# A change to a kernel

A Trainium2 kernel in Tile. Each change is traced through the code before it is run; then its result is given, and at the end why.

## The inputs

From the reference program:

~~~python
D_MODEL = 1024
BATCH = 1
SEQ = 512
DEPTH = 2
CTX_LEN = 256
GRID_W = 64
EPS = 1e-6
HEAD_DIM = 64
N_Q_HEADS = 8
N_KV_HEADS = 2
Q_PER_KV = N_Q_HEADS // N_KV_HEADS
AXIS_DIM = HEAD_DIM // 2
ROPE_THETA = 10000.0
Q_BLOCK = 128
ATTN_WIDTH = N_Q_HEADS * HEAD_DIM
KV_WIDTH = N_KV_HEADS * HEAD_DIM
GMLP_GROUPS = 8
GMLP_GROUP_DIM = 64
GMLP_WIDTH = GMLP_GROUPS * GMLP_GROUP_DIM
GMLP_CHUNK = 128
MIX_IN_WIDTH = ATTN_WIDTH + 2 * KV_WIDTH + 2 * GMLP_WIDTH
MIX_SPLITS = (ATTN_WIDTH, ATTN_WIDTH + KV_WIDTH, ATTN_WIDTH + 2 * KV_WIDTH,
              ATTN_WIDTH + 2 * KV_WIDTH + GMLP_WIDTH)
MIX_OUT_WIDTH = ATTN_WIDTH + GMLP_WIDTH
S5_GROUPS = 32
S5_GROUP_DIM = 16
S5_STATE = 64
S5_WIDTH = S5_GROUPS * S5_GROUP_DIM
N_EXPERT_GROUPS = 4
EXPERTS_PER_GROUP = 8
N_EXPERTS = N_EXPERT_GROUPS * EXPERTS_PER_GROUP
TOP_K_INNER = 2
EXPERT_HIDDEN = 512
MOE_BLOCK = 256
kernel_name = 'hybrid_flow_gqa_gmlp_s5_hmoe'
~~~

The reference program's inputs, by name, type and shape:

~~~text
x: float32 [1, 512, 1024]
c: float32 [1, 1024]
ctx: float32 [1, 256, 1024]
c_ctx: float32 [1024]
w_mod: float32 [2, 1024, 6144]
b_mod: float32 [2, 6144]
norm_mix_g: float32 [2, 1024]
norm_ffn_g: float32 [2, 1024]
mix_w_in: float32 [1, 1024, 1792]
mix_w_out: float32 [1, 1024, 1024]
q_norm_g: float32 [1, 64]
k_norm_g: float32 [1, 64]
gmlp_norm_g: float32 [1, 512]
gmlp_w_spatial: float32 [1, 8, 128, 128]
gmlp_b_spatial: float32 [1, 8, 128]
s5_w_in: float32 [1, 1024, 512]
s5_a_re: float32 [1, 2, 32, 64]
s5_a_im: float32 [1, 2, 32, 64]
s5_log_dt: float32 [1, 2, 32]
s5_b_re: float32 [1, 2, 32, 64, 16]
s5_b_im: float32 [1, 2, 32, 64, 16]
s5_c_re: float32 [1, 2, 32, 16, 64]
s5_c_im: float32 [1, 2, 32, 16, 64]
s5_d: float32 [1, 512]
s5_w_glu: float32 [1, 512, 512]
s5_b_glu: float32 [1, 512]
s5_w_out: float32 [1, 512, 1024]
moe_w_group: float32 [2, 1024, 4]
moe_b_group: float32 [2, 4]
moe_w_router: float32 [2, 1024, 32]
moe_b_router: float32 [2, 32]
moe_w1: float32 [2, 32, 1024, 512]
moe_w3: float32 [2, 32, 1024, 512]
moe_w2: float32 [2, 32, 512, 1024]
final_norm_g: float32 [1024]
~~~

## The kernel

This version passes the check below. Parts that the changes do not touch are left out, as marked.

~~~python
from contextlib import ExitStack
import numpy as np
import concourse.bass as bass
import concourse.tile as tile
from concourse import mybir
from concourse._compat import with_exitstack
F32 = mybir.dt.float32
I32 = mybir.dt.int32
BF16 = mybir.dt.bfloat16
AF = mybir.ActivationFunctionType
OP = mybir.AluOpType
AX = mybir.AxisListType
PSUM = bass.MemoryType.PSUM
DRAM = bass.MemoryType.DRAM
D = 1024
KD = 8
SEQ = 512
CTX = 256
NT = 6
NCT = 2
EPS = 1e-6
NW = 5
def _constants():
    c = {}
    c["ident"] = np.eye(128, dtype=np.float32)
    r = np.arange(128)
    s2 = np.zeros((128, 2), np.float32)
    for i in range(2):
        s2[r % 32 == i, i] = 1.0
    c["s2"] = s2
    c["tri"] = (r[:, None] < r[None, :]).astype(np.float32)
    c["slot"] = np.tile((r % 64).astype(np.float32)[None], (128, 1))
    tok = r[:, None] + 128 * np.arange(NT)[None]
    c["tok"] = (tok + 1).astype(np.float32)
    row = np.repeat(np.arange(SEQ // 64), 64).astype(np.float32)
    col = np.tile(np.arange(64), SEQ // 64).astype(np.float32)
    inv = np.power(np.float32(10000.0), -np.arange(0, 32, 2, dtype=np.float32) / np.float32(32))
    ar, ac = row[:, None] * inv[None], col[:, None] * inv[None]
    cos = np.concatenate([np.cos(ar), np.cos(ar), np.cos(ac), np.cos(ac)], axis=1)
    sin = np.concatenate([-np.sin(ar), np.sin(ar), -np.sin(ac), np.sin(ac)], axis=1)
    for name, t in (("cos", cos), ("sin", sin)):
        c[name] = t.reshape(4, 128, 64).transpose(1, 0, 2).reshape(128, 256)
    z = np.zeros((128, 352), np.float32)
    z[:, 112:240] = np.eye(128)
    c["shift"] = z
    sel = np.zeros((128, 128), np.float32)
    sel[np.arange(16), 112 + np.arange(16)] = 1.0
    c["selp"] = sel
    dm = np.zeros((128, 16), np.float32)
    dm[np.arange(16), np.arange(16)] = 1.0
    c["dmask"] = dm
    c["half"] = (r >= 64).astype(np.float32)[:, None]
    c["far"] = (200000.0 + 4.0 * r).astype(np.float32)[:, None]
    c["g2"] = np.tile(np.array([4.0 - i for i in range(4)], np.float32)[None], (128, 1))
    c["e2"] = np.tile(np.array([8.0 - i for i in range(8)], np.float32)[None], (128, 1))
    offs, parts, at = {}, [], 0
    for k, v in c.items():
        v = np.ascontiguousarray(v, dtype=np.float32)
        offs[k] = (at, v.shape[1])
        at += v.shape[1]
        parts.append(v)
    bsel = np.zeros((12, 12, 32), np.float32)
    for i in range(12):
        bsel[i, i] = 1.0
    base = np.repeat(np.arange(1024, dtype=np.float32)[:, None], 128, axis=1)
    arrays = {"cpack": np.concatenate(parts, axis=1), "bsel": bsel.reshape(12, 384), "rankbase": base}
    return arrays, offs
_CONSTS, _COFF = _constants()
class Kernel:
    def __init__(self, tc, ctx, args):
        self.tc, self.nc, self.ctx = tc, tc.nc, ctx
        for k, v in args.items():
            setattr(self, k, v)
        self.wpool = ctx.enter_context(tc.tile_pool(name="wpool", bufs=NW))
        self.const = ctx.enter_context(tc.tile_pool(name="const", bufs=1))
        self.sm = ctx.enter_context(tc.tile_pool(name="sm", bufs=2))
        self.psA = ctx.enter_context(tc.tile_pool(name="psA", bufs=4, space=PSUM))
        self.psB = ctx.enter_context(tc.tile_pool(name="psB", bufs=2, space=PSUM))
        self.dram = ctx.enter_context(tc.tile_pool(name="dram", bufs=1, space=DRAM))
        self.evac_n = 0
    def pa(self, shape, name="pa"):
        t = self.psA.tile([128, 512], F32, name=name, tag="A")
        n = 1
        for s in shape[1:]:
            n *= s
        v = t[:shape[0], :n]
        if len(shape) == 3:
            v = v.rearrange("p (a b) -> p a b", a=shape[1])
        return v
    def pb(self, name="pb"):
        return self.psB.tile([128, 2, 512], F32, name=name, tag="B")
    def wload(self, src, shape, name="W"):
        w = self.wpool.tile([128, 4096], F32, name=name, tag="W")
        n = 1
        for s in shape:
            n *= s
        v = w[:, :n].rearrange("p (a b) -> p a b", a=shape[0])
        self.nc.sync.dma_start(v, src)
        return v
    def evac(self, out, in_):
        self.evac_n += 1
        if self.evac_n % 2:
            self.nc.vector.tensor_copy(out, in_)
        else:
            self.nc.scalar.copy(out, in_)
    def rsqrt(self, ss, n, scale, name="rs"):
        nc, sm = self.nc, self.sm
        v = sm.tile([128, n], F32, name=name + "v", tag="rsv", bufs=1)
        nc.vector.tensor_scalar(v, ss, scale, EPS, op0=OP.mult, op1=OP.add)
        i = sm.tile([128, n], I32, name=name + "i", tag="rsi", bufs=1)
        nc.vector.tensor_single_scalar(i, v.bitcast(I32), 1, op=OP.arith_shift_right)
        j = sm.tile([128, n], I32, name=name + "j", tag="rsj", bufs=1)
        nc.vector.tensor_scalar(j, i, -1.0, 1597463007.0, op0=OP.mult, op1=OP.add)
        y = sm.tile([128, n], F32, name=name + "y", tag="rsy", bufs=2)
        t = sm.tile([128, n], F32, name=name + "t", tag="rst", bufs=1)
        src = j.bitcast(F32)
        for _ in range(3):
            nc.vector.tensor_mul(t, src, src)
# ... lines 119 to 122 left out
    def rows_T(self, rows, nrows, n, name):
        nc = self.nc
        a = self.sm.tile([nrows * n, 128], F32, name=name + "r", tag="rowsT")
        nc.gpsimd.dma_start(a, rows)
        p = self.pa([128, nrows * n], name="prow")
        nc.tensor.transpose(p, a, self.ident[:nrows * n, :nrows * n])
        t = self.const.tile([128, nrows * n], F32, name=name)
        nc.vector.tensor_copy(t, p)
        return t
    def bcast(self, col, name="pbc"):
        p = self.pb(name)
        for kf in range(KD):
            self.nc.tensor.transpose(p[:, kf // 4, (kf % 4) * 128:(kf % 4 + 1) * 128],
                                     col[:, kf:kf + 1].to_broadcast([128, 128]), self.ident)
        return p
    def setup(self):
        nc, const = self.nc, self.const
        cp = const.tile([128, _CONSTS["cpack"].shape[1]], F32, name="cpack")
        nc.scalar.dma_start(cp, self.cpack)
        self.c = {k: cp[:, a:a + n] for k, (a, n) in _COFF.items()}
        self.ident = self.c["ident"]
        self.tri16 = const.tile([128, 128], BF16, name="tri16")
        nc.vector.tensor_copy(self.tri16, self.c["tri"])
        self.ones16 = const.tile([128, 128], BF16, name="ones16")
        nc.vector.memset(self.ones16, 1.0)
        self.bselt = const.tile([12, 384], F32, name="bselt")
        nc.scalar.dma_start(self.bselt, self.bsel)
        self.X = const.tile([128, NT, D], F32, name="X")
        cc = self.sm.tile([16, 128], F32, name="cc")
# ... lines 152 to 158 left out
        self.sc = const.tile([128, KD, 32], F32, name="sc")
# ... lines 160 to 162 left out
        for l in range(2):
            b = const.tile([12, 512], F32, name=f"bm{l}")
            nc.scalar.dma_start(b, self.in_b_mod[l].rearrange("(a n) -> a n", n=512))
            self.bm.append(b)
            self.M.append(const.tile([128, 6, KD, 2], F32, name=f"M{l}"))
# ... lines 168 to 171 left out
    def adaln_load(self, l, i):
        return self.wload(self.in_w_mod[l][:, i * 512:(i + 1) * 512].rearrange("(k p) n -> p k n", p=128),
                          (KD, 512))
    def adaln_piece(self, l, i, w):
# ... lines 176 to 182 left out
        s = self.sm.tile([128, 512], F32, name="adp", tag="adp")
# ... lines 184 to 190 left out
    def stats(self, tiles):
        nc = self.nc
        n = len(tiles)
        ss = self.sm.tile([128, n], F32, name="ss")
        for i, t in enumerate(tiles):
            junk = self.pb("junk")
            nc.scalar.activation(junk.rearrange("p a n -> p (a n)"), self.X[:, t], AF.Square,
                                 accum_out=ss[:, i:i + 1])
        return self.rsqrt(ss, n, 1.0 / D)
    def scale1(self, l, v, g, name):
        t = self.const.tile([128, KD, 2], F32, name=name)
        self.nc.vector.scalar_tensor_tensor(t, self.M[l][:, v], 1.0, g[:, :, None].to_broadcast([128, KD, 2]),
                                            op0=OP.add, op1=OP.mult)
        return t
    def modulated_T(self, l, hT, rs, pool):
        nc = self.nc
        A = self.scale1(l, 1, self.gmix[l], f"Amix{l}")
        for cond, tiles in ((1, range(NCT)), (0, range(NCT, NT))):
            xh = []
            for t in tiles:
                h = pool.tile([128, D], F32, name="xh", tag="xh")
# ... lines 212 to 227 left out
    def brow(self, pool, src, n, name):
        t = pool.tile([128, n], F32, name=name)
        self.nc.gpsimd.dma_start(t, bass.AP(tensor=src.tensor, offset=src.offset, ap=[[0, 128], [1, n]]))
        return t
    def rope_tables(self, pool, g, scale, name):
# ... lines 233 to 236 left out
        cg = pool.tile([128, 4, 64], F32, name=name + "c")
        sg = pool.tile([128, 4, 64], F32, name=name + "s")
# ... lines 239 to 247 left out
    def qk_norm(self, raw, H, tabs, pool, name):
        nc = self.nc
        gb, cg, sg = tabs
        ss = self.sm.tile([128, NT * H], F32, name=name + "ss")
        for t in range(NT):
            sq = pool.tile([128, H, 64], F32, name="sq", tag="sq", bufs=2)
# ... lines 254 to 256 left out
        for t in range(NT):
# ... lines 258 to 263 left out
            b = pool.tile([128, H, 64], F32, name="rb", tag="rb", bufs=2)
# ... lines 265 to 271 left out
            nc.vector.tensor_add(x, x, b)
    def proj(self, hT, w, t, n):
        p = self.pa([128, 512], name="pj")
        for k in range(KD):
            self.nc.tensor.matmul(p[:, :n], hT[:, k, t * 128:(t + 1) * 128], w[:, k], start=(k == 0),
                                  stop=(k == KD - 1))
        return p[:, :n]
    def mixer0(self, bg):
# ... lines 280 to 282 left out
        with tc.tile_pool(name="mx", bufs=1) as pool:
            kT = pool.tile([128, 2, NT * 128], F32, name="kT")
            V = pool.tile([128, NT, 128], F32, name="V")
            vg = pool.tile([128, NT, 512], F32, name="vg")
            qraw = pool.tile([128, NT, 8, 64], F32, name="qraw")
            rs = self.stats(range(NT))
            with tc.tile_pool(name="hTp", bufs=1) as hp_, ExitStack() as es:
                hT = hp_.tile([128, KD, NT * 128], F32, name="hT")
                with tc.tile_pool(name="xhp", bufs=4) as xp:
                    self.modulated_T(0, hT, rs, xp)
                p2 = es.enter_context(tc.tile_pool(name="mx2", bufs=1))
                lng = self.brow(p2, self.in_gmlp_norm_g[0], 512, "lng")
                kraw = p2.tile([128, NT, 2, 64], F32, name="kraw")
                kt = self.rope_tables(p2, self.in_k_norm_g[0], 1.0, "kt")
                qt = self.rope_tables(p2, self.in_q_norm_g[0], 0.125, "qt")
                W = self.wload(wi[:, :, 512:768], (KD, 256))
# ... lines 299 to 302 left out
                W = self.wload(wi[:, :, 0:512], (KD, 512))
# ... lines 304 to 308 left out
                W = self.wload(wi[:, :, 1280:1792], (KD, 512))
                mv = self.sm.tile([128, NT, 2], F32, name="mv")
                for t in range(NT):
                    p = self.proj(hT, W, t, 512)
                    nc.scalar.activation(vg[:, t], p, AF.Gelu_apprx_tanh)
                    st = self.sm.tile([128, 6], F32, name="bst")
# ... lines 315 to 321 left out
                for t in range(NT):
# ... lines 323 to 325 left out
                    ksw = p2.tile([128, 2, 64], F32, name="ksw", tag="sq", bufs=2)
# ... lines 327 to 330 left out
                wspT = p2.tile([128, 8, 128], F32, name="wspT")
# ... lines 332 to 341 left out
                W = self.wload(wi[:, :, 768:1280], (KD, 512))
                for t in range(NT):
                    p = self.proj(hT, W, t, 512)
                    u = p2.tile([128, 512], F32, name="u", tag="sq", bufs=2)
                    nc.scalar.activation(u, p, AF.Gelu_apprx_tanh)
                    nc.gpsimd.tensor_mul(vg[:, t], vg[:, t], u)
            WO = [self.wload(wo[:, :, n * 512:(n + 1) * 512], (KD, 512), name="WO") for n in range(2)]
            with tc.tile_pool(name="mx3", bufs=1) as p3:
                G = {}
                qTs = []
                for i in range(2):
                    qTs.append(p3.tile([128, 8, 128], F32, name=f"qT{i}"))
                    nc.gpsimd.memset(qTs[i], 0.0)
                order = [2, 3, 4, 5, 0, 1]
                for it, t in enumerate(order):
# ... lines 357 to 369 left out
                    rsum = self.sm.tile([128, 8], F32, name="rsum")
                    for h in range(8):
                        kv = h // 4
                        ks = kT[:, 0 if h % 2 == kv else 1]
                        S = self.pb("S")
# ... lines 375 to 382 left out
                        nm = self.sm.tile([128, 1], F32, name="nm", bufs=3)
                        nc.vector.tensor_reduce(nm, sv, axis=AX.XY, op=OP.max, negate=True)
                        P = p3.tile([128, NT * 128], F32, name="P", tag="P", bufs=3)
                        nc.scalar.activation(P[:, :nk * 128].rearrange("p (a n) -> p a n", a=sv.shape[1]), sv, AF.Exp,
                                             bias=nm, accum_out=rsum[:, h:h + 1])
                        PT = p3.tile([128, NT, 128], F32, name="PT", tag="PT", bufs=2)
# ... lines 389 to 399 left out
                    rinv = self.sm.tile([128, 8], F32, name="rinv")
                    nc.vector.reciprocal(rinv, rsum)
                    o = p3.tile([128, 8, 64], F32, name="o", tag="o", bufs=2)
                    nc.vector.tensor_mul(o, ops, rinv[:, :, None].to_broadcast([128, 8, 64]))
                    catT = p3.tile([128, KD, 128], F32, name="catT", tag="catT", bufs=2)
# ... lines 405 to 417 left out
    def bvec(self, pool, l, v, cond, name, bufs=1):
        p = self.bcast(self.M[l][:, v, :, cond])
        t = pool.tile([128, D], F32, name=name, tag=name, bufs=bufs)
        self.evac(t.rearrange("p (a n) -> p a n", a=2), p)
        return t
    def out_proj(self, t, catT, nk, WO, G):
        nc = self.nc
        for n in range(2):
            p = self.pa([128, 512], name="py")
            for k in range(nk):
                nc.tensor.matmul(p, catT[:, k], WO[n][:, k], start=(k == 0), stop=(k == nk - 1))
            y = self.sm.tile([128, 512], F32, name="yg", tag="adp")
            nc.vector.tensor_mul(y, p, G[:, n * 512:(n + 1) * 512])
            nc.gpsimd.tensor_add(self.X[:, t, n * 512:(n + 1) * 512], self.X[:, t, n * 512:(n + 1) * 512], y)
    def ffn_in(self, l, tiles, pool, fD, lg):
# ... lines 433 to 435 left out
        wr = pool.tile([128, KD, 36], F32, name="wr")
        nc.gpsimd.dma_start(wr[:, :, 0:4], self.in_moe_w_group[l].rearrange("(p k) n -> p k n", k=KD))
        nc.gpsimd.dma_start(wr[:, :, 4:36], self.in_moe_w_router[l].rearrange("(p k) n -> p k n", k=KD))
        br = pool.tile([128, 36], F32, name="br")
        for src, a, n in ((self.in_moe_b_group[l], 0, 4), (self.in_moe_b_router[l], 4, 32)):
            nc.gpsimd.dma_start(br[:, a:a + n], bass.AP(tensor=src.tensor, offset=src.offset, ap=[[0, 128], [1, n]]))
        A = self.scale1(l, 4, self.gffn[l], f"Affn{l}")
        vec = {}
        for t in sorted(tiles, key=lambda t: (t < NCT, t)):
            i = t - t0
            cond = 1 if t < NCT else 0
            if cond not in vec:
                p = self.bcast(A[:, :, cond])
                a = pool.tile([128, D], F32, name="ffA", tag="ffA", bufs=1)
# ... lines 450 to 453 left out
            f = pool.tile([128, D], F32, name="f", tag="f", bufs=2)
# ... lines 455 to 458 left out
            fT = pool.tile([128, 2, 512], F32, name="fT", tag="fT", bufs=2)
# ... lines 460 to 468 left out
    def first_max(self, pool, v, n, pref, name):
        nc = self.nc
        nt = v.shape[1]
        m = pool.tile([128, nt], F32, name=name + "m")
        nc.vector.tensor_reduce(m, v, axis=AX.X, op=OP.max)
        e = pool.tile([128, nt, n], F32, name=name + "e")
        nc.vector.tensor_tensor(e, v, m[:, :, None].to_broadcast([128, nt, n]), op=OP.is_equal)
        nc.vector.tensor_mul(e, e, pref[:, None, :].to_broadcast([128, nt, n]))
        q = pool.tile([128, nt], F32, name=name + "q")
        nc.vector.tensor_reduce(q, e, axis=AX.X, op=OP.max)
        nc.vector.tensor_tensor(e, e, q[:, :, None].to_broadcast([128, nt, n]), op=OP.is_equal)
        return m, e
    def route(self, lg, nt, pool, keep):
        nc = self.nc
        T = nt * 128
        gl = lg[:, :, 0:4]
        el = lg[:, :, 4:36].rearrange("p t (g e) -> p t g e", g=4)
        gm, gh = self.first_max(pool, gl, 4, self.c["g2"], "rg")
        gd = pool.tile([128, nt, 4], F32, name="gd")
        nc.vector.tensor_sub(gd, gl, gm[:, :, None].to_broadcast([128, nt, 4]))
        tmp = pool.tile([128, nt, 4, 8], F32, name="rtmp")
        nc.vector.tensor_mul(tmp, el, gh[:, :, :, None].to_broadcast([128, nt, 4, 8]))
        sel = pool.tile([128, nt, 8], F32, name="sel")
        nc.vector.tensor_reduce(sel, tmp.rearrange("p t g e -> p t e g"), axis=AX.X, op=OP.add)
        m1, h1 = self.first_max(pool, sel, 8, self.c["e2"], "r1")
        nc.vector.scalar_tensor_tensor(sel, h1, -3.0e38, sel, op0=OP.mult, op1=OP.add)
        m2, h2 = self.first_max(pool, sel, 8, self.c["e2"], "r2")
        dm = pool.tile([128, nt], F32, name="dm")
        nc.vector.tensor_sub(dm, m2, m1)
        nc.scalar.activation(gd, gd, AF.Exp)
        nc.scalar.activation(dm, dm, AF.Exp)
        oh = pool.tile([128, 2, nt, 32], F32, name="oh")
        for k, h in enumerate((h1, h2)):
            nc.vector.tensor_mul(oh[:, k].rearrange("p t (g e) -> p t g e", g=4),
                                 gh[:, :, :, None].to_broadcast([128, nt, 4, 8]),
                                 h[:, :, None, :].to_broadcast([128, nt, 4, 8]))
        ohs = pool.tile([128, nt, 32], BF16, name="ohs")
        nc.vector.tensor_add(ohs, oh[:, 0], oh[:, 1])
        p1 = self.pa([128, nt, 32])
        nc.tensor.matmul(p1, self.tri16, ohs, start=True, stop=True)
        p2 = self.pa([128, nt, 32])
        nc.tensor.matmul(p2, self.ones16, ohs, start=True, stop=True)
        cum = pool.tile([128, nt + 1, 32], F32, name="cum")
        nc.vector.memset(cum[:, 0], 0.0)
        for t in range(nt):
            nc.vector.tensor_add(cum[:, t + 1], cum[:, t], p2[:, t])
        cnt = keep.tile([128, 32], I32, name="cnt")
        nc.vector.tensor_copy(cnt, cum[:, nt])
        rank = pool.tile([128, nt, 32], F32, name="rank")
        nc.vector.tensor_add(rank, p1, cum[:, :nt])
        rk = keep.tile([128, 2, nt], F32, name="rk")
        for k in range(2):
            rt = pool.tile([128, nt, 32], F32, name="rt")
            nc.vector.tensor_mul(rt, rank, oh[:, k])
            nc.vector.tensor_reduce(rk[:, k], rt, axis=AX.X, op=OP.add)
        wk = pool.tile([128, 2, nt], F32, name="wk")
        gs = pool.tile([128, nt], F32, name="gs")
        nc.vector.tensor_reduce(gs, gd, axis=AX.X, op=OP.add)
        g2 = pool.tile([128, nt], F32, name="gs2")
        nc.vector.scalar_tensor_tensor(g2, dm, 1.0, gs, op0=OP.add, op1=OP.mult)
        nc.vector.reciprocal(wk[:, 0], g2)
        nc.vector.tensor_mul(wk[:, 1], wk[:, 0], dm)
        R = keep.tile([128, 2, nt, 32, 2], F32, name="R")
        tokc = self.c["tok"]
        for k in range(2):
            tk = pool.tile([128, nt], F32, name="tk")
            nc.vector.tensor_scalar(tk, tokc[:, :nt], float(k * T), None, op0=OP.add)
            nc.vector.tensor_mul(R[:, k, :, :, 0], oh[:, k], tk[:, :, None].to_broadcast([128, nt, 32]))
            nc.gpsimd.tensor_mul(R[:, k, :, :, 1], oh[:, k], wk[:, k][:, :, None].to_broadcast([128, nt, 32]))
        return cnt, rk, R
    def slot_table(self, pool, rk, R, nt, base, experts, name):
        nc = self.nc
        T = nt * 128
        e0, ne = experts
        p = self.pa([128, 2 * ne], name="ptab")
        for k in range(2):
            r = pool.tile([128, nt], F32, name=name + "r", tag="tbr", bufs=2)
            if isinstance(base, float):
                nc.vector.tensor_scalar(r, rk[:, k], base, None, op0=OP.subtract)
            else:
                nc.vector.tensor_scalar(r, rk[:, k], base, None, op0=OP.subtract)
            a = pool.tile([128, nt, 128], F32, name=name + "a", tag="tba", bufs=2)
            nc.vector.tensor_tensor(a, self.c["slot"][:, None, :].to_broadcast([128, nt, 128]),
                                    r[:, :, None].to_broadcast([128, nt, 128]), op=OP.is_equal)
            for t in range(nt):
                nc.tensor.matmul(p, a[:, t], R[:, k, t, e0:e0 + ne].rearrange("p e c -> p (e c)"),
                                 start=(k == 0 and t == 0), stop=(k == 1 and t == nt - 1))
        tab = pool.tile([128, ne, 2], F32, name=name + "t", tag=name + "t")
        nc.vector.tensor_copy(tab.rearrange("p e c -> p (e c)"), p)
        v = tab[:, :, 0]
        em = pool.tile([128, ne], F32, name=name + "em", tag="tbem")
        nc.vector.tensor_scalar(em, v, 0.0, self.c["far"], op0=OP.is_equal, op1=OP.mult)
        k2 = pool.tile([128, ne], F32, name=name + "k2", tag="tbk2")
        nc.vector.tensor_scalar(k2, v, float(T), 2.0 * T, op0=OP.is_gt, op1=OP.mult)
        z = pool.tile([128, ne], F32, name=name + "z", tag="tbz")
        nc.vector.tensor_scalar(z, v, 1.0, 2.0, op0=OP.subtract, op1=OP.mult)
        nc.vector.scalar_tensor_tensor(z, z, self.c["half"], em, op0=OP.add, op1=OP.add)
        si = pool.tile([128, ne], I32, name=name + "s", tag=name + "s")
        nc.vector.tensor_copy(si, z)
        gi = pool.tile([128, ne], I32, name=name + "g", tag=name + "g")
        nc.vector.tensor_sub(gi, z, k2)
        return gi, si, tab[:, :, 1]
    def expert_block(self, pool, W, gi, si, wt, T, fD, yD):
        nc = self.nc
        W1, W3, W2 = W
        xg = self.xgs[self.xgn % len(self.xgs)]
        self.xgn += 1
        nc.gpsimd.indirect_dma_start(out=xg, out_offset=None, in_=fD,
                                     in_offset=bass.IndirectOffsetOnAxis(ap=gi, axis=0),
                                     bounds_check=2 * T - 1, oob_is_err=False)
        p = self.pa([128, 4, 128], name="pxT")
        for j in range(4):
            nc.tensor.transpose(p[:, j], xg[:, j * 128:(j + 1) * 128], self.ident)
        xT = pool.tile([128, 4, 128], F32, name="xT", tag="xT", bufs=2)
        nc.vector.tensor_copy(xT, p)
        ph = self.pb("ph")
        for w, Wx in enumerate((W1, W3)):
            for k in range(KD):
                lhs = xT[:, k % 4, (k // 4) * 64:(k // 4) * 64 + 64]
                for n in range(2):
                    nc.tensor.matmul(ph[64 * n:64 * n + 64, w, :256], lhs, Wx[:, k, n * 256:(n + 1) * 256],
                                     start=(k == 0), stop=(k == KD - 1), tile_position=(0, 64 * n))
        h = pool.tile([128, 256], F32, name="h", tag="h", bufs=2)
        nc.scalar.activation(h, ph[:, 0, :256], AF.Silu)
        nc.vector.tensor_mul(h, h, ph[:, 1, :256])
        p = self.pa([128, 2, 128], name="phT")
        for q in range(2):
            nc.tensor.transpose(p[:, q], h[:, q * 128:(q + 1) * 128], self.ident)
        hT = pool.tile([128, 2, 128], F32, name="hT", tag="hT", bufs=2)
        nc.vector.tensor_copy(hT, p)
        py = self.pa([128, 512], name="py")
        for k in range(4):
            lhs = hT[:, k % 2, (k // 2) * 64:(k // 2) * 64 + 64]
            for n in range(2):
                nc.tensor.matmul(py[64 * n:64 * n + 64], lhs, W2[:, k, n * 512:(n + 1) * 512],
                                 start=(k == 0), stop=(k == 3), tile_position=(0, 64 * n))
        y = pool.tile([128, 512], F32, name="y", tag="y", bufs=3)
        nc.vector.tensor_scalar(y, py, wt, None, op0=OP.mult)
        nc.gpsimd.indirect_dma_start(out=yD, out_offset=bass.IndirectOffsetOnAxis(ap=si, axis=0), in_=y,
                                     in_offset=None, bounds_check=4 * T - 1, oob_is_err=False)
    def moe(self, l, tiles):
        nc, tc = self.nc, self.tc
        nt = len(tiles)
        T = nt * 128
        w13 = [self.in_moe_w1[l], self.in_moe_w3[l]]
        w2 = self.in_moe_w2[l]
        fD = self.dram.tile([2 * T, 512], F32, name=f"fD{l}")
        yD = self.dram.tile([4 * T, 512], F32, name=f"yD{l}")
        with tc.tile_pool(name="moe", bufs=1) as pool:
            self.xgs = [pool.tile([128, 512], F32, name=f"xg{i}") for i in range(3)]
            self.xgn = 0
            for x in self.xgs:
                nc.gpsimd.memset(x, 0.0)
            lg = pool.tile([128, nt, 36], F32, name="lg")
            with tc.tile_pool(name="moef", bufs=1) as fp:
                self.ffn_in(l, tiles, fp, fD, lg)
            with tc.tile_pool(name="moer", bufs=1) as rp:
                cnt, rk, R = self.route(lg, nt, rp, pool)
            tabs = [self.slot_table(pool, rk, R, nt, 64.0 * b, (0, 32), f"tb{b}") for b in range(2)]
            def load(e):
                w = [self.wload(x[e].rearrange("(k p) n -> p k n", p=128), (KD, 512)) for x in w13]
                w.append(self.wload(w2[e].rearrange("(k p) n -> p k n", p=128), (4, 1024)))
                return w
            for e in range(32):
                W = load(e)
                gi, si, wt = tabs[0]
                self.expert_block(pool, W, gi[:, e:e + 1], si[:, e:e + 1], wt[:, e:e + 1], T, fD, yD)
                n = nc.values_load(cnt[0:1, e:e + 1], min_val=0, max_val=T)
                with tc.If(n > 64):
                    gi, si, wt = tabs[1]
                    self.expert_block(pool, W, gi[:, e:e + 1], si[:, e:e + 1], wt[:, e:e + 1], T, fD, yD)
                    with tc.If(n > 128):
                        with tc.For_i(128, n, 64) as i:
                            bt = pool.tile([128, 1], F32, name="bt")
                            nc.gpsimd.dma_start(bt, self.rankbase[bass.ds(i, 1), :].rearrange("o p -> p o"))
                            g, s, w = self.slot_table(pool, rk, R, nt, bt, (e, 1), "tbx")
                            self.expert_block(pool, W, g, s, w, T, fD, yD)
            for t in tiles:
                cond = 1 if t < NCT else 0
                i = t - tiles[0]
                G = self.bvec(pool, l, 5, cond, "gate5", bufs=1)
                ys = []
                for k in range(2):
                    y = pool.tile([128, D], F32, name="yk", tag="yk", bufs=4)
                    nc.gpsimd.dma_start(y, yD[(k * T + i * 128) * 2:(k * T + i * 128 + 128) * 2].rearrange("(p h) n -> p (h n)", h=2))
                    ys.append(y)
                nc.vector.tensor_add(ys[0], ys[0], ys[1])
                nc.vector.tensor_mul(ys[0], ys[0], G)
                nc.gpsimd.tensor_add(self.X[:, t], self.X[:, t], ys[0])
    def exp32(self, pool, x, P, n, name):
        nc = self.nc
        t = {k: pool.tile([P, n], F32, name=name + k) for k in ("x", "k", "r", "q", "s")}
        ki = pool.tile([P, n], I32, name=name + "ki")
        k1 = pool.tile([P, n], I32, name=name + "k1")
        v = nc.vector
        v.tensor_scalar(t["x"], x, -170.0, 88.0, op0=OP.max, op1=OP.min)
        v.tensor_scalar(ki, t["x"], 1.4426950408889634, None, op0=OP.mult)
        v.tensor_copy(t["k"], ki)
        v.scalar_tensor_tensor(t["r"], t["k"], -0.693359375, t["x"], op0=OP.mult, op1=OP.add)
        v.scalar_tensor_tensor(t["r"], t["k"], 2.12194440e-4, t["r"], op0=OP.mult, op1=OP.add)
        f = 1.0
        cs = []
        for i in range(1, 12):
            f *= i
            cs.append(1.0 / f)
        v.tensor_scalar(t["q"], t["r"], cs[-1], None, op0=OP.mult)
        for c in cs[-2::-1]:
            v.scalar_tensor_tensor(t["q"], t["q"], c, t["r"], op0=OP.add, op1=OP.mult)
        v.tensor_scalar(t["q"], t["q"], 1.0, None, op0=OP.add)
        v.tensor_single_scalar(k1, ki, 1, op=OP.arith_shift_right)
        v.tensor_copy(t["s"], k1)
        v.tensor_sub(t["k"], t["k"], t["s"])
        for part in ("s", "k"):
            v.tensor_scalar(ki, t[part], 127.0, 8388608.0, op0=OP.add, op1=OP.mult)
            v.tensor_mul(t["q"], t["q"], ki.bitcast(F32))
        return t["q"]
    def wrap(self, pool, th, n, name):
        v = self.nc.vector
        ki = pool.tile([128, n], I32, name=name + "ki")
        k = pool.tile([128, n], F32, name=name + "k")
        r = pool.tile([128, n], F32, name=name + "r")
# ... lines 690 to 700 left out
    def cmul(self, o, a, b, t, eng=None):
        v = eng or self.nc.vector
        v.tensor_mul(t[0], a[0], b[0])
        v.tensor_mul(t[1], a[1], b[1])
        v.tensor_sub(t[0], t[0], t[1])
        v.tensor_mul(t[1], a[0], b[1])
        v.tensor_mul(o[1], a[1], b[0])
        v.tensor_add(o[1], o[1], t[1])
        v.tensor_copy(o[0], t[0])
    def s5_params(self, pool):
# ... lines 711 to 713 left out
        for nm in ("Bbr", "Bbi", "Cr", "Ci"):
            out[nm] = pool.tile([128, 32, 16], F32, name=nm)
        for nm in ("LEr", "LEi", "LPr", "LPi"):
            out[nm] = pool.tile([128, 32, 8], F32, name=nm)
        for nm in ("R8", "c8", "s8"):
            out[nm] = pool.tile([128, 32], F32, name=nm)
        with tc.tile_pool(name="s5t", bufs=1) as tp:
            rows = tp.tile([32, 3, 128], F32, name="rows")
            nc.gpsimd.dma_start(rows[:, 0], self.in_s5_a_re[0].rearrange("d (a g) n -> (d a) (g n)", g=2))
            nc.gpsimd.dma_start(rows[:, 1], self.in_s5_a_im[0].rearrange("d (a g) n -> (d a) (g n)", g=2))
            ldt = tp.tile([32, 2], F32, name="ldt")
# ... lines 725 to 730 left out
            prm = tp.tile([128, 3, 32], F32, name="prm")
# ... lines 732 to 735 left out
            T = {k: tp.tile([128, 32], F32, name="s5" + k) for k in
# ... lines 737 to 760 left out
            pw = [tp.tile([128, 9, 32], F32, name=f"pw{i}") for i in range(2)]
# ... lines 762 to 792 left out
            for nm, (src, pick) in raw.items():
                t = tp.tile([32, 2048], F32, name="bc", tag="bc", bufs=2)
# ... lines 795 to 805 left out
                else:
                    o = tp.tile([128, 32, 16], F32, name="raw" + nm)
# ... lines 808 to 815 left out
            tmp = tp.tile([128, 32, 16], F32, name="btmp")
# ... lines 817 to 823 left out
    def unit_square(self, c, s, t):
        v = self.nc.vector
        v.tensor_mul(t[0], c, c)
        v.tensor_mul(t[1], s, s)
        v.scalar_tensor_tensor(s, s, 2.0, c, op0=OP.mult, op1=OP.mult)
        v.tensor_sub(c, t[0], t[1])
        v.tensor_mul(t[0], c, c)
        v.tensor_mul(t[1], s, s)
        v.tensor_add(t[0], t[0], t[1])
        v.tensor_scalar(t[0], t[0], -0.5, 1.5, op0=OP.mult, op1=OP.add)
        v.tensor_mul(c, c, t[0])
        v.tensor_mul(s, s, t[0])
    def s5_prep(self, s, prm, pool, dD):
# ... lines 837 to 839 left out
        sh = [128, 4, 8, 16]
        o = {}
        def pair(L, B, neg, name, eng):
# ... lines 843 to 846 left out
            er = pool.tile(sh, F32, name=name + "r", tag=name + "r", bufs=1)
            ei = pool.tile(sh, F32, name=name + "i", tag=name + "i", bufs=1)
            t = pool.tile(sh, F32, name=name + "t", tag="EPt", bufs=1)
# ... lines 850 to 858 left out
        rc = pool.tile([128, 4, 96], F32, name="rc", tag="rc", bufs=1)
        rs = pool.tile([128, 4, 96], F32, name="rs_", tag="rs_", bufs=1)
        w = pool.tile([128, 2, 4], F32, name="rw", tag="rw")
        t2 = pool.tile([128, 2, 4], F32, name="rt2", tag="rt2")
# ... lines 863 to 866 left out
        tr_ = pool.tile([128, 4, 64], F32, name="rtt", tag="rtt")
# ... lines 868 to 884 left out
        for ri, E in enumerate((Er, Ei)):
# ... lines 886 to 888 left out
            W = pool.tile([128, 4, 128], F32, name=f"W{ri}", tag=f"W{ri}")
# ... lines 890 to 896 left out
        KK = []
        for d in range(2):
# ... lines 899 to 908 left out
            k = pool.tile([128, 64], F32, name=f"KK{d}", tag=f"KK{d}")
            nc.scalar.copy(k, p)
            KK.append(k)
        Tm = pool.tile([128, 4, 8, 16], F32, name="Tm", tag="Tm")
# ... lines 913 to 922 left out
    def mixer1(self):
        nc, tc = self.nc, self.tc
        v, g = nc.vector, nc.gpsimd
        L = 1
        with ExitStack() as es:
            prm = self.s5_params(es.enter_context(tc.tile_pool(name="s5p", bufs=1)))
            hs = es.enter_context(ExitStack())
            hp = hs.enter_context(tc.tile_pool(name="s5h", bufs=1, side="right"))
            hT = hp.tile([128, KD, NT * 128], F32, name="hT1")
            rs = self.stats(range(NT))
            with tc.tile_pool(name="xhp1", bufs=4, side="right") as xp:
                self.modulated_T(L, hT, rs, xp)
            pool = es.enter_context(tc.tile_pool(name="s5", bufs=1))
            dD = pool.tile([16, 512], F32, name="dD")
# ... lines 937 to 941 left out
            U = pool.tile([128, 32, 96], F32, name="U")
            Ur = pool.tile([128, 32, 96], F32, name="Ur")
            with hs:
                W = self.wload(self.in_s5_w_in[0].rearrange("(k p) n -> p k n", p=128), (KD, 512))
                with tc.tile_pool(name="s5u", bufs=1, side="right") as up:
                    u = up.tile([96, 32, 8, 16], F32, name="u")
# ... lines 948 to 962 left out
            yp = es.enter_context(tc.tile_pool(name="s5y", bufs=1))
            yg = yp.tile([128, 8, 16, 16], F32, name="yg")
            with tc.tile_pool(name="s5s", bufs=1) as sp:
                self.c2 = [sp.tile([128, 4, 32], F32, name=f"c2{i}") for i in range(2)]
                H2 = [sp.tile([128, 4, 2, 2, 64], F32, name=f"H2{i}") for i in range(1)]
# ... lines 968 to 976 left out
            with tc.tile_pool(name="s5g", bufs=1) as sp:
                gT = sp.tile([128, 4, 8, 64], F32, name="gT")
# ... lines 979 to 987 left out
                mT = sp.tile([128, 4, 64, 8], F32, name="mT")
                wg = self.wpool.tile([128, 4096], F32, name="wg", tag="W")[:, :2048].rearrange("p (a n) -> p a n", a=4)
                wov = self.wpool.tile([128, 4096], F32, name="wo5", tag="W").rearrange("p (a n) -> p a n", a=4)
# ... lines 991 to 996 left out
                wgp = sp.tile([128, 4, 4, 8, 16], F32, name="wgp")
# ... lines 998 to 1001 left out
                for b in range(2):
                    for h in range(2):
# ... lines 1004 to 1009 left out
                        sg = sp.tile([128, 512], F32, name="sg", tag="sg", bufs=2)
# ... lines 1011 to 1013 left out
                G = self.bvec(sp, L, 2, 0, "gate1")
                for t in range(4):
                    for n in range(2):
# ... lines 1017 to 1020 left out
                        y = self.sm.tile([128, 512], F32, name="yg1", tag="adp")
# ... lines 1022 to 1024 left out
    def s5_bglu(self, pool):
        nc = self.nc
        a = self.sm.tile([4, 128], F32, name="bgr", tag="rowsT")
        for b in range(2):
            for h in range(2):
                sv = self.in_s5_b_glu[0].rearrange("(b a h q) -> b h a q", b=2, a=8, h=2)[b, h]
                nc.gpsimd.dma_start(a[2 * b + h:2 * b + h + 1].rearrange("o (a q) -> o a q", a=8), sv[None])
        p = self.pa([128, 4])
        nc.tensor.transpose(p, a, self.ident[:4, :4])
        t = pool.tile([128, 4], F32, name="bglu")
        nc.vector.tensor_copy(t, p)
        return t
    def s5_slice(self, s, o, prm, U, Ur, H2, py, sp):
# ... lines 1038 to 1040 left out
        V = []
# ... lines 1042 to 1047 left out
                    nc.tensor.matmul(p[64 * h:64 * h + 64, x], o["W"][ri][:, x, 64 * h:64 * h + 64],
                                     (U if d == 0 else Ur)[:, gg], start=True, stop=True, tile_position=(0, 64 * h))
            V.append(p)
        sh = [128, 4, 96]
        z = [sp.tile(sh, F32, name=f"z{i}", tag=f"z{i}") for i in range(2)]
        t = [sp.tile(sh, F32, name=f"zt{i}", tag=f"zt{i}") for i in range(2)]
# ... lines 1054 to 1059 left out
        for x in range(4):
            R = prm["R8"][:, 4 * s + x:4 * s + x + 1].to_broadcast([128, 96])
# ... lines 1062 to 1064 left out
        a = [sp.tile([128, 4, 64], F32, name=f"za{i}", tag=f"za{i}") for i in range(4)]
# ... lines 1066 to 1089 left out
    def final(self):
        nc = self.nc
        with self.tc.tile_pool(name="fin", bufs=1) as pool:
            gb = self.brow(pool, self.in_final_norm_g, D, "gb")
            o = self.out.rearrange("o (t p) d -> (o t) p d", p=128)
            for t in range(4):
                rs = self.stats([NCT + t])
                y = pool.tile([128, D], F32, name="yo", tag="yo", bufs=2)
                nc.vector.scalar_tensor_tensor(y, self.X[:, NCT + t], rs[:, 0:1], gb, op0=OP.mult, op1=OP.mult)
                nc.sync.dma_start(o[t], y)
# ... lines 1100 to 1103 left out
        def piece(l, i):
            return lambda: self.adaln_piece(l, i, self.adaln_load(l, i))
        bg = [piece(0, i) for i in range(4, 12)] + [piece(1, i) for i in range(12)]
        for _ in range(2):
# ... lines 1108 to 1114 left out
def kernel_body(ctx, tc, args):
    k = Kernel(tc, ctx, args)
    k.build()
_INS = ['x', 'c', 'ctx', 'c_ctx', 'w_mod', 'b_mod', 'norm_mix_g', 'norm_ffn_g', 'mix_w_in', 'mix_w_out',
# ... lines 1119 to 1122 left out
def kernel(**inputs):
# ... lines 1124 to 1130 left out
    for name in _INS:
        a = _np.ascontiguousarray(inputs[name])
        arrays[f"in_{name}_dram"] = a
        args[f"in_{name}"] = nc.dram_tensor(f"in_{name}_dram", a.shape, _mybir.dt.from_np(a.dtype),
                                            kind="ExternalInput").ap()
    for name, a in _CONSTS.items():
        arrays[f"c_{name}_dram"] = a
        args[name] = nc.dram_tensor(f"c_{name}_dram", a.shape, _mybir.dt.from_np(a.dtype),
                                    kind="ExternalInput").ap()
    args["out"] = nc.dram_tensor("out_0_dram", (1, 512, 1024), _mybir.dt.float32, kind="ExternalOutput").ap()
# ... lines 1141 to 1145 left out
~~~

## The check

Each version is built for the chip and then run in the instruction-level simulator with its race detector on. The run must end, and the outputs must be finite and agree with the reference within bounds. A version can fail by a data race, a semaphore race, a deadlock, NaN or inf, wrong values, a read of memory that it has not written, or a refusal by the build. The simulator fills memory that was never written with NaN and refuses most reads of bytes that still belong to an earlier tile. Tile gives a tile its slot at its first write; tiles of one tag take their slots in the order in which the code first writes them, while other ready work may be reordered; a deadlock over slots is found when the kernel is built. The race detector takes semaphore waits and drains, with what follows from them, as order. Queue order serves between TensorE's matmuls and transposes, except in the row-tile case below; on another engine it does not order a compute instruction's write after an earlier compute instruction's read, whatever the distance. It also counts as data races, when nothing orders them, two engines on one PSUM bank and 32-partition quadrant, reads included; two matmuls from different row tiles of one tiling mode into one bank and quadrant; and two Pool instructions in which different Q7 cores both read or both write the same 16 partitions, the cores being counted from each operand's start partition. A wait on an engine's compute instruction covers its earlier compute instructions. Most reads of SBUF or PSUM bytes last written under another tensor's name are refused, padding included.

## Change 1, to the kernel above

~~~diff
--- before.py
+++ after.py
@@ -20,6 +20,7 @@
 NCT = 2
 EPS = 1e-6
 NW = 5
+NX = 2
 def _constants():
     c = {}
     c["ident"] = np.eye(128, dtype=np.float32)
@@ -89,8 +90,8 @@
         return v
     def pb(self, name="pb"):
         return self.psB.tile([128, 2, 512], F32, name=name, tag="B")
-    def wload(self, src, shape, name="W"):
-        w = self.wpool.tile([128, 4096], F32, name=name, tag="W")
+    def wload(self, src, shape, name="W", pool=None):
+        w = (pool or self.wpool).tile([128, 4096], F32, name=name, tag="W")
         n = 1
         for s in shape:
             n *= s
@@ -568,29 +569,36 @@
         gi = pool.tile([128, ne], I32, name=name + "g", tag=name + "g")
         nc.vector.tensor_sub(gi, z, k2)
         return gi, si, tab[:, :, 1]
-    def expert_block(self, pool, W, gi, si, wt, T, fD, yD):
-        nc = self.nc
-        W1, W3, W2 = W
+    def gather(self, pool, gi, T, fD):
         xg = self.xgs[self.xgn % len(self.xgs)]
         self.xgn += 1
-        nc.gpsimd.indirect_dma_start(out=xg, out_offset=None, in_=fD,
-                                     in_offset=bass.IndirectOffsetOnAxis(ap=gi, axis=0),
-                                     bounds_check=2 * T - 1, oob_is_err=False)
+        self.nc.gpsimd.indirect_dma_start(out=xg, out_offset=None, in_=fD,
+                                          in_offset=bass.IndirectOffsetOnAxis(ap=gi, axis=0),
+                                          bounds_check=2 * T - 1, oob_is_err=False)
+        return xg
+    def gathered_T(self, pool, xg):
+        nc = self.nc
         p = self.pa([128, 4, 128], name="pxT")
         for j in range(4):
             nc.tensor.transpose(p[:, j], xg[:, j * 128:(j + 1) * 128], self.ident)
         xT = pool.tile([128, 4, 128], F32, name="xT", tag="xT", bufs=2)
         nc.vector.tensor_copy(xT, p)
-        ph = self.pb("ph")
+        return xT
+    def expert_block(self, pool, W, xT, si, wt, T, yD, between=None):
+        nc = self.nc
+        W1, W3, W2 = W
+        ph = [self.pa([128, 256], name=f"ph{w}") for w in range(2)]
         for w, Wx in enumerate((W1, W3)):
             for k in range(KD):
                 lhs = xT[:, k % 4, (k // 4) * 64:(k // 4) * 64 + 64]
                 for n in range(2):
-                    nc.tensor.matmul(ph[64 * n:64 * n + 64, w, :256], lhs, Wx[:, k, n * 256:(n + 1) * 256],
+                    nc.tensor.matmul(ph[w][64 * n:64 * n + 64], lhs, Wx[:, k, n * 256:(n + 1) * 256],
                                      start=(k == 0), stop=(k == KD - 1), tile_position=(0, 64 * n))
         h = pool.tile([128, 256], F32, name="h", tag="h", bufs=2)
-        nc.scalar.activation(h, ph[:, 0, :256], AF.Silu)
-        nc.vector.tensor_mul(h, h, ph[:, 1, :256])
+        nc.scalar.activation(h, ph[0], AF.Silu)
+        nc.vector.tensor_mul(h, h, ph[1])
+        if between is not None:
+            between()
         p = self.pa([128, 2, 128], name="phT")
         for q in range(2):
             nc.tensor.transpose(p[:, q], h[:, q * 128:(q + 1) * 128], self.ident)
@@ -614,8 +622,10 @@
         w2 = self.in_moe_w2[l]
         fD = self.dram.tile([2 * T, 512], F32, name=f"fD{l}")
         yD = self.dram.tile([4 * T, 512], F32, name=f"yD{l}")
-        with tc.tile_pool(name="moe", bufs=1) as pool:
+        with tc.tile_pool(name="moe", bufs=1) as pool, ExitStack() as es:
             self.xgs = [pool.tile([128, 512], F32, name=f"xg{i}") for i in range(3)]
+            self.xge = pool.tile([128, 512], F32, name="xge")
+            nc.gpsimd.memset(self.xge, 0.0)
             self.xgn = 0
             for x in self.xgs:
                 nc.gpsimd.memset(x, 0.0)
@@ -625,36 +635,65 @@
             with tc.tile_pool(name="moer", bufs=1) as rp:
                 cnt, rk, R = self.route(lg, nt, rp, pool)
             tabs = [self.slot_table(pool, rk, R, nt, 64.0 * b, (0, 32), f"tb{b}") for b in range(2)]
-            def load(e):
-                w = [self.wload(x[e].rearrange("(k p) n -> p k n", p=128), (KD, 512)) for x in w13]
-                w.append(self.wload(w2[e].rearrange("(k p) n -> p k n", p=128), (4, 1024)))
-                return w
+            wx = es.enter_context(tc.tile_pool(name="wx", bufs=NX))
+            chunks = []
+            def load_next():
+                i = len(chunks)
+                if i == 96:
+                    return
+                e, c = divmod(i, 3)
+                sh = (KD, 512) if c < 2 else (4, 1024)
+                src = (w13[c] if c < 2 else w2)[e].rearrange("(k p) n -> p k n", p=128)
+                pool_ = self.wpool if i % (NW + NX) < NW else wx
+                chunks.append(self.wload(src, sh, pool=pool_))
+            for _ in range(NW + NX):
+                load_next()
+            xT = [None] * 33
+            gi = tabs[0][0]
+            xgs = {e: self.gather(pool, gi[:, e:e + 1], T, fD) for e in range(2)}
+            xT[0] = self.gathered_T(pool, xgs[0])
             for e in range(32):
-                W = load(e)
-                gi, si, wt = tabs[0]
-                self.expert_block(pool, W, gi[:, e:e + 1], si[:, e:e + 1], wt[:, e:e + 1], T, fD, yD)
+                W = chunks[3 * e:3 * e + 3]
+                _, si, wt = tabs[0]
+                def ahead(e=e):
+                    if e + 1 < 32:
+                        xT[e + 1] = self.gathered_T(pool, xgs[e + 1])
+                if e + 2 < 32:
+                    xgs[e + 2] = self.gather(pool, gi[:, e + 2:e + 3], T, fD)
+                self.expert_block(pool, W, xT[e], si[:, e:e + 1], wt[:, e:e + 1], T, yD, ahead)
                 n = nc.values_load(cnt[0:1, e:e + 1], min_val=0, max_val=T)
                 with tc.If(n > 64):
-                    gi, si, wt = tabs[1]
-                    self.expert_block(pool, W, gi[:, e:e + 1], si[:, e:e + 1], wt[:, e:e + 1], T, fD, yD)
+                    g1, s1, w1 = tabs[1]
+                    x1 = self.gathered_T(pool, self.gather_x(pool, g1[:, e:e + 1], T, fD))
+                    self.expert_block(pool, W, x1, s1[:, e:e + 1], w1[:, e:e + 1], T, yD)
                     with tc.If(n > 128):
                         with tc.For_i(128, n, 64) as i:
                             bt = pool.tile([128, 1], F32, name="bt")
                             nc.gpsimd.dma_start(bt, self.rankbase[bass.ds(i, 1), :].rearrange("o p -> p o"))
                             g, s, w = self.slot_table(pool, rk, R, nt, bt, (e, 1), "tbx")
-                            self.expert_block(pool, W, g, s, w, T, fD, yD)
-            for t in tiles:
-                cond = 1 if t < NCT else 0
-                i = t - tiles[0]
-                G = self.bvec(pool, l, 5, cond, "gate5", bufs=1)
-                ys = []
-                for k in range(2):
-                    y = pool.tile([128, D], F32, name="yk", tag="yk", bufs=4)
-                    nc.gpsimd.dma_start(y, yD[(k * T + i * 128) * 2:(k * T + i * 128 + 128) * 2].rearrange("(p h) n -> p (h n)", h=2))
-                    ys.append(y)
-                nc.vector.tensor_add(ys[0], ys[0], ys[1])
-                nc.vector.tensor_mul(ys[0], ys[0], G)
-                nc.gpsimd.tensor_add(self.X[:, t], self.X[:, t], ys[0])
+                            x1 = self.gathered_T(pool, self.gather_x(pool, g, T, fD))
+                            self.expert_block(pool, W, x1, s, w, T, yD)
+                for _ in range(3):
+                    load_next()
+            es.close()
+            with tc.tile_pool(name="comb", bufs=1) as pool:
+                for t in tiles:
+                    cond = 1 if t < NCT else 0
+                    i = t - tiles[0]
+                    G = self.bvec(pool, l, 5, cond, "gate5", bufs=1)
+                    ys = []
+                    for k in range(2):
+                        y = pool.tile([128, D], F32, name="yk", tag="yk", bufs=4)
+                        nc.sync.dma_start(y, yD[(k * T + i * 128) * 2:(k * T + i * 128 + 128) * 2].rearrange("(p h) n -> p (h n)", h=2))
+                        ys.append(y)
+                    nc.vector.tensor_add(ys[0], ys[0], ys[1])
+                    nc.vector.tensor_mul(ys[0], ys[0], G)
+                    nc.vector.tensor_add(self.X[:, t], self.X[:, t], ys[0])
+    def gather_x(self, pool, gi, T, fD):
+        self.nc.gpsimd.indirect_dma_start(out=self.xge, out_offset=None, in_=fD,
+                                          in_offset=bass.IndirectOffsetOnAxis(ap=gi, axis=0),
+                                          bounds_check=2 * T - 1, oob_is_err=False)
+        return self.xge
     def exp32(self, pool, x, P, n, name):
         nc = self.nc
         t = {k: pool.tile([P, n], F32, name=name + k) for k in ("x", "k", "r", "q", "s")}
~~~

### Trace

1. Hunks in order.
- `NX = 2`; `wload` takes a `pool`, tag "W", [128, 4096] fp32.
- `expert_block` splits into `gather` (`self.xgs` rotation), `gathered_T` (PSUM tag "A", SBUF tag "xT", `bufs=2`) and the rest.
- `ph` moves from one "B" tile to two "A" tiles, one bank each; `between()` runs after the `h` multiply.
- New tile `xge` with a memset; new pool `wx`; `load_next` prefetches 7 chunks, then 3 after each `If`.
- Gathers run two experts ahead, `xT` one ahead; the overflow paths use `gather_x`.
- The combine moves to pool `comb`, its loads to `nc.sync`, its last add to `nc.vector`.

2. Weight slots. Chunk i goes to `wpool` when i % 7 < 5, else to `wx`: 0-4 `wpool`, 5-6 `wx`, 7-11 `wpool`, 12-13 `wx`. Does a load need a slot held by a later reader? Before e=0, chunks 0-6 fill exactly 5+2 slots. After the `If` of e=0, chunks 0-2 are dead; 7, 8, 9 take those three `wpool` slots. After e=1, chunks 3, 4 (`wpool`) and 5 (`wx`) are dead; 10, 11 go to `wpool`, 12 to `wx`. In general chunk i replaces i-7, which has the same residue and pool, and the loads after expert e (3e+7 to 3e+9) replace 3e to 3e+2. For e=15: 52-54 replace 45-47. After e=29 chunks 94 and 95 load, then `i == 96` returns. `chunks[93:96]` exists for e=31. The loads stand after the `If` that last reads `W`, so no cycle forms. Whether `build` keeps another "W" tile live across `moe` is left out.

3. Gather rotation. `xgn` now advances only in `gather`, so expert e uses buffer e % 3. On trip 0, `xgs[2]` fills buffer 2 while `ahead` reads buffer 1. On trip 1, `xgs[3]` overwrites buffer 0, last read by `xT[0] = self.gathered_T(pool, xgs[0])`, earlier in the code on the same tile, so Tile tracks the write after the read. On trip 29, `xgs[31]` fills buffer 1, read for `xT[28]` on trip 27. Rows skipped by `bounds_check` keep the memset zeros or older finite rows, and `si` for empty slots carries the `far` offset, so the scatter drops them. `xge` is memset before any `gather_x`, and `fD` is written in `ffn_in` before the first gather.

4. Tag "xT", two slots. Allocations on trip e in code order: `xT[e]` (earlier), `xT[e+1]` in `ahead`, `x1` in `If(n > 64)`, a second `x1` in the `For_i`, then `xT[e+2]` on the next trip. Is a slot free for `x1`? `xT[e]` is last read by the `ph` matmuls of the main block, before the `If`. `xT[e+1]` stays live across the `If`. One slot is free, and the first `x1` takes it. The first `x1` is last read by the `ph` matmuls of its own block, before the nested `If`, so the loop's `x1` has that slot again. At most two tiles are live at any write. A strict alternation of slots would send the loop's `x1` onto `xT[e+1]`, but slots come from the free pool at first write, where the slot of the dead `x1` is available. A release inside the `If` serving an allocation inside the nested loop is needed here with no spare slot; the printed lifetimes allow it. On trip 31 `ahead` allocates nothing.

5. PSUM tag "A", four banks. Order in a main block: `ph0`, `ph1`, `pxT`, `phT`, `py`. `py` is the fifth and needs one release: `ph0` is last read by `nc.scalar.activation(h, ph[0], AF.Silu)`, which depends on nothing later. In the loop, `ptab`, `pxT`, `ph0`, `ph1` come first; `ptab` is freed by its `tensor_copy`, `pxT` by the copy to `xT`, so `phT` and `py` find slots. No "A" tile is live across an `If`.

6. Accumulation in `ph[w]`. Group n=0 writes partitions 0-63, n=1 partitions 64-127, columns 0-255, each with `start=(k == 0)`. The Trainium skill, "PSUM — Partial Sum Buffer", states that a first matmul clears the bits only in its bank and the quadrants it writes; quadrants 0-1 and 2-3 are disjoint. Both tile positions have row 0, so no two row tiles meet. ScalarE reads the bank of `ph[0]`, VectorE that of `ph[1]`, and both reads follow the writes by tile dependency. `pxT` and `phT` are other live tiles in other banks. `tensor_mul(h, h, ph[1])` has a single PSUM input, [128, 256] on all operands.

7. SBUF space. Per partition: `wpool` 80 KiB; `const` holds `X` 24 KiB, `cpack` 1419 columns (5.5 KiB) and about 8 KiB more; `sm` is near 10 KiB. Pool `moe` for nt=6: `xgs` 6, `xge` 2, `R` 3, `tba` 6, `xT` 4, `h` 2, `hT` 2, `y` 6, tables and `lg` about 3, 34 KiB. `wx` adds 32 KiB and opens after `moef` and `moer` close. The total is about 194 KiB, 14 KiB under the usable 208 KiB that the Trainium skill, "SBUF — State Buffer", gives. `es.close()` frees `wx` before `comb` takes 4×4 + 4 = 20 KiB, which used to sit in `moe`. Some tile lines are left out, so the sum is approximate.

8. Combine. The `yD` loads are plain fp32 copies with contiguous 1024-element rows, legal from the SP queue. The Trainium skill, "DMA: Bandwidth & Descriptors", states that a shared queue never orders a read after an earlier DMA write; the order rests on the dependency through the `yD` pool tile, which gives a completion wait on either queue. `comb` reuses bytes of `wx`: every chunk was read by matmuls before release, and `y` and `G` are written under their own names before any read. The three VectorE operations form a chain through `ys[0]`, all starting at partition 0. With `gate5` at `bufs=1`, each `G` is read within its own trip.

9. Prefetched DMAs across an `If`. Chunks 3e+3 to 3e+6 and `xgs[e+2]` are issued before the `If` and read after it; the `If` body touches `xge` and `W` only. Both writer and reader lie outside the block, so their waits do not depend on the branch taken.

10. Weighing. No printed line gives a certain fault. The riskiest new access is the write of `x1` into tag "xT" inside the `If` and the `For_i` while `xT[e+1]` is held; it closes because the `ph` matmuls, the last readers of `xT[e]` and of the first `x1`, precede each new allocation. The remaining risks, in order: a slot deadlock there at build time, a stale `xT[e+1]` if the slot were reassigned inside the branch, then space. The forecast is a pass.

Verdict before the run: it passes the check (chance of passing: 62 in 100).

### Result

The version deadlocked.

~~~text
DeadlockException: Deadlock detected!
Tile W_3375 (needed by I-3376, InstDMACopy from kernel.py::99) is waiting for a slot of tag 'W' (without tag= or offset=, a tile's tag is its name) of pool 'wpool' (bufs=5); all of that tag's slots are held by W_3086, W_3088, W_3090, W_3092, W_3094.
Tile pbc_11702 (needed by I-11703, InstMatmult from kernel.py::136) is waiting for a slot of tag 'B' of pool 'psB' (bufs=2); all of that tag's slots are held by pbc_11666, pbc_11684.
Tile W_3647 (needed by I-3648, InstDMACopy from kernel.py::99) is waiting for a slot of tag 'W' (without tag= or offset=, a tile's tag is its name) of pool 'wx' (bufs=2); all of that tag's slots are held by W_3096, W_3098.
Tile xT_3202 (needed by I-3193, BassTileConditionalBlock from kernel.py::665) is waiting for a slot of tag 'xT' (without tag= or offset=, a tile's tag is its name) of pool 'moe' (bufs=2); only 1 of that tag's slots is held (by xT_3158), but this control-flow block can't start until as many are free as its body uses.
If the tiles on a line above must be live at the same time, raise bufs= for their tag or give some of them another tag.
  line 1180, in kernel: with _tile.TileContext(nc) as tc:
~~~

## Trying a fix

The fourth line is the root: the conditional block at kernel.py::665 needs xT_3202, but tag "xT" of pool 'moe' has bufs=2 and xT_3158 holds one. That holder is xT[1], written by `ahead` on trip 0 and read only after the `If`. The block's body writes "xT" twice, once under `If(n > 64)` and once in `For_i`, and the block must find its slots free before it starts; reuse inside the body does not lower that demand to one. The skipped readers keep W_3086 to W_3094, W_3096 and W_3098 held, and the pbc line is likely a follow-on. The change's lookahead across the `If` set this off. The repair can give the body two slots no outside tile holds: a tag of its own separates them, and both overflow calls take it here.

~~~diff
--- before.py
+++ after.py
@@ -577,10 +577,10 @@
                                           bounds_check=2 * T - 1, oob_is_err=False)
         return xg
-    def gathered_T(self, pool, xg):
+    def gathered_T(self, pool, xg, tag="xT"):
         nc = self.nc
         p = self.pa([128, 4, 128], name="pxT")
         for j in range(4):
             nc.tensor.transpose(p[:, j], xg[:, j * 128:(j + 1) * 128], self.ident)
-        xT = pool.tile([128, 4, 128], F32, name="xT", tag="xT", bufs=2)
+        xT = pool.tile([128, 4, 128], F32, name=tag, tag=tag, bufs=2)
         nc.vector.tensor_copy(xT, p)
         return xT
@@ -665,5 +665,5 @@
                 with tc.If(n > 64):
                     g1, s1, w1 = tabs[1]
-                    x1 = self.gathered_T(pool, self.gather_x(pool, g1[:, e:e + 1], T, fD))
+                    x1 = self.gathered_T(pool, self.gather_x(pool, g1[:, e:e + 1], T, fD), "xTx")
                     self.expert_block(pool, W, x1, s1[:, e:e + 1], w1[:, e:e + 1], T, yD)
                     with tc.If(n > 128):
@@ -672,5 +672,5 @@
                             nc.gpsimd.dma_start(bt, self.rankbase[bass.ds(i, 1), :].rearrange("o p -> p o"))
                             g, s, w = self.slot_table(pool, rk, R, nt, bt, (e, 1), "tbx")
-                            x1 = self.gathered_T(pool, self.gather_x(pool, g, T, fD))
+                            x1 = self.gathered_T(pool, self.gather_x(pool, g, T, fD), "xTx")
                             self.expert_block(pool, W, x1, s, w, T, yD)
                 for _ in range(3):
~~~

Tag "xTx" has two slots and only the two overflow tiles use it, so the block no longer competes with xT[e+1]. Tag "xT" keeps at most xT[e] and xT[e+1]. The W loads can then follow each block. The new tag adds 4 KiB per partition, about 198 of 208 KiB by the trace's sum. No "A", "h" or "hT" tile needs to live across the block. A hidden fault in the combine or in left-out code remains possible; a pass is likelier. Chance of passing: 80 in 100.

The patched version passed the check.

The run confirms that the build no longer deadlocks and the outputs agree; the patched version was not run on a chip. The patch cures the fault for the check: both overflow calls get "xTx", and the prefetch, the early gathers and `xT` one ahead stay. It gives up 4 KiB per partition, by sum and not by measurement. Whether `bufs=3` on "xT" would do was not run. The printed code shows no other place to mend.

## Why change 1 failed

The deciding rule is in the message: a control-flow block "can't start until as many are free as its body uses". A tile held across the block by a reader behind it can therefore close a cycle. Before the change the same two allocations stood in the `If`, but `xT` was made and read inside each `expert_block`, so no "xT" tile had to live across it.

On a chip. The build stops while the instructions are being ordered, so no program exists and nothing reaches a chip.

The trace in hindsight. Step 4 reached the right tag and closed it wrongly: "One slot is free, and the first `x1` takes it", then "the loop's `x1` has that slot again." It assumed that slots are taken tile by tile inside the `If`, so that one free slot is enough for the block to start. It counted peak liveness, not what the block claims at entry. The step even noted "no spare slot" and passed on with "the printed lifetimes allow it".

The printed code gave the count: two `gathered_T` calls under `with tc.If(n > 64)`, `bufs=2`, and `xT[e + 1]` written in `ahead` before the `If` and read after it. Step 5 asked of tag "A" whether a tile lives across an `If`; step 4 saw one for "xT" and accepted it. Tag "A" also shows that the demand is likely capped at `bufs`: the body allocates eleven such tiles on four banks, and the patched version passes.

Step 10 repeated the false closure. Step 9's "the `If` body touches `xge` and `W` only" holds for the gather and weight buffers alone: the body also allocates tag "xT", reads `fD` and writes `yD`.

In step 7, `cpack` has 1414 columns, not 1419; the 5.5 KiB stands.

To carry over. When a tile stays live across a `tc.If`, count for its tag the slots held at the block's entry against all tiles of that tag allocated in the body, nested blocks included, likely up to `bufs`. Do not count on a release inside the body to lower what the block claims at entry.
